# A change to a kernel

A Trainium2 kernel in Tile for eight cores. Each change is traced through the code before it is run; then its result is given, and at the end why.

## The inputs

From the reference program:

~~~python
D_MODEL = 1024
BATCH = 1
SEQ = 1024
DEPTH = 2
N_MIXERS = 2
EXPAND = 2
D_INNER = EXPAND * D_MODEL
CONF_KERNEL = 31
HEADDIM = 64
SSD_HEADS = D_INNER // HEADDIM
SSD_GROUPS = 4
D_STATE = 128
SSD_CONV = 5
CHUNK = 128
SSD_CONV_DIM = D_INNER + 2 * SSD_GROUPS * D_STATE
SSD_IN = D_INNER + SSD_CONV_DIM + 2 * SSD_HEADS
N_CONF_LAYERS = (DEPTH + 1) // 2
N_SSD_LAYERS = DEPTH // 2
EPS = 1e-5
kernel_name = "bidir_conformer_ssd_hybrid"
_drawn_inputs = setup_float32
def setup_float32(seed: int = 0) -> dict:
    key = jax.random.key(0)
    ks = jax.random.split(key, 20)
    f32 = jnp.float32
    NC, NS = N_CONF_LAYERS, N_SSD_LAYERS
    x = jax.random.normal(ks[0], (BATCH, SEQ, D_MODEL), f32)
    norm_w = 1.0 + 0.02 * jax.random.normal(ks[1], (DEPTH, D_MODEL), f32)
    final_norm_w = 1.0 + 0.02 * jax.random.normal(ks[2], (D_MODEL,), f32)
    cm_w_in = jax.random.normal(ks[3], (NC, D_MODEL, 3 * D_INNER), f32) * D_MODEL ** -0.5
    cm_dw_w = jax.random.normal(ks[4], (NC, CONF_KERNEL, D_INNER), f32) * CONF_KERNEL ** -0.5
    cm_dw_b = 0.02 * jax.random.normal(ks[5], (NC, D_INNER), f32)
    cm_ln_w = 1.0 + 0.02 * jax.random.normal(ks[6], (NC, D_INNER), f32)
    cm_ln_b = 0.02 * jax.random.normal(ks[7], (NC, D_INNER), f32)
    cm_w_out = jax.random.normal(ks[8], (NC, D_INNER, D_MODEL), f32) * D_INNER ** -0.5
    ssd_w_in = jax.random.normal(ks[9], (NS, D_MODEL, SSD_IN), f32) * D_MODEL ** -0.5
    ssd_conv_w = jax.random.normal(ks[10], (NS, SSD_CONV, SSD_CONV_DIM), f32) * SSD_CONV ** -0.5
    ssd_conv_b = 0.02 * jax.random.normal(ks[11], (NS, SSD_CONV_DIM), f32)
    u = jax.random.uniform(ks[12], (NS, 2, SSD_HEADS), f32)
    dt0 = jnp.exp(u * (math.log(0.1) - math.log(0.001)) + math.log(0.001))
    ssd_dt_bias = dt0 + jnp.log(-jnp.expm1(-dt0))
    ssd_A_log = jnp.log(jax.random.uniform(ks[13], (NS, 2, SSD_HEADS), f32, 1.0, 16.0))
    ssd_D = 1.0 + 0.1 * jax.random.normal(ks[14], (NS, SSD_HEADS), f32)
    ssd_norm_w = 1.0 + 0.02 * jax.random.normal(ks[15], (NS, D_INNER), f32)
    ssd_w_out = jax.random.normal(ks[16], (NS, D_INNER, D_MODEL), f32) * D_INNER ** -0.5
    return {"x": x, "norm_w": norm_w, "final_norm_w": final_norm_w,
            "cm_w_in": cm_w_in, "cm_dw_w": cm_dw_w, "cm_dw_b": cm_dw_b,
            "cm_ln_w": cm_ln_w, "cm_ln_b": cm_ln_b, "cm_w_out": cm_w_out,
            "ssd_w_in": ssd_w_in, "ssd_conv_w": ssd_conv_w, "ssd_conv_b": ssd_conv_b,
            "ssd_dt_bias": ssd_dt_bias, "ssd_A_log": ssd_A_log, "ssd_D": ssd_D,
            "ssd_norm_w": ssd_norm_w, "ssd_w_out": ssd_w_out}
def setup_float32(seed=0):
    import zlib
    import numpy as np
    out = dict(_drawn_inputs(seed))
    spreads = {}
    factors = {'final_norm_w': 2.783,
     'cm_dw_b': 3.303,
     'cm_ln_w': 5.369,
     'cm_ln_b': 6.457,
     'ssd_conv_b': 2.683,
     'ssd_norm_w': 3.952}
    for name, (base, spread) in spreads.items():
        noise = np.random.default_rng([zlib.crc32(name.encode()), seed]).standard_normal(out[name].shape)
        drawn = base * np.exp(spread * noise) if base else spread * noise
        out[name] = __import__('jax').numpy.asarray(drawn.astype(out[name].dtype))
    for name, factor in factors.items():
        out[name] = (out[name] * factor).astype(out[name].dtype)
    return out
def setup_inputs():
    return {k: jnp.asarray(v).astype(jnp.bfloat16) for k, v in setup_float32(0).items()}
~~~

## The kernel

This version passes the check below. Parts that the changes do not touch are left out, as marked.

~~~python
from contextlib import ExitStack
import concourse.bass as bass
from concourse import mybir
BF = mybir.dt.bfloat16
F32 = mybir.dt.float32
ACT = mybir.ActivationFunctionType
ALU = mybir.AluOpType
ENG = mybir.EngineType
G = [list(range(8))]
EPS = 1e-5
def input_shard_spec():
    return {}
def kernel(tc, ins, outs):
    nc = tc.nc
    x = ins["x"][0]
    out = outs[0][0]
    sdma = nc.sync.dma_start
    gdma = nc.gpsimd.dma_start
    with (
        tc.sbuf_pool(name="const", bufs=1) as cp,
        tc.sbuf_pool(name="big", bufs=1) as bp,
        tc.sbuf_pool(name="work", bufs=2) as wp,
        tc.psum_pool(name="psum", bufs=1) as pp,
        tc.tile_pool(name="dram", bufs=1, space=bass.MemoryType.DRAM) as dp,
        ExitStack() as order,
    ):
        def k4(name, shape):
            return bp.tile(shape, BF, name=name, tag="k4", bufs=8)
        def k2(name, shape):
            return bp.tile(shape, BF, name=name, tag="k2", bufs=8)
        def k8(name, shape):
            return bp.tile(shape, BF, name=name, tag="k8", bufs=4)
        def ps_mm(name="mm"):
            return pp.tile([128, 512], F32, name=name, tag="mm", bufs=4)
        def ps_acc(name="acc"):
            return pp.tile([128, 512], F32, name=name, tag="acc", bufs=2)
        def ps_tp(name="tp"):
            return pp.tile([128, 1024], BF, name=name, tag="tp", bufs=2)
        man = {ENG.SP, ENG.PE, ENG.Activation, ENG.Pool}
        order.enter_context(tc.manual_schedule(engines=man | {ENG.DVE}))
        xt = [k4(f"xt{i}", [128, 2, 1024]) for i in range(4)]
        for i in range(2):
            sdma(out=xt[i][:], in_=x[i * 256:(i + 1) * 256, :].rearrange("(a p) d -> p a d", p=128))
# ... lines 44 to 47 left out
        wv = [k4(f"w1_{j}", [128, 8, 256]) for j in range(3)]
# ... lines 49 to 53 left out
        dww = cp.tile([32, 256], BF, name="dww")
        nc.vector.memset(dww[:], 0.0)
        sdma(out=dww[0:31, :], in_=ins["cm_dw_w"][0][:, bass.ds(pid * 256, 256)])
        vec = cp.tile([38, 128], BF, name="vec")
# ... lines 58 to 66 left out
        sdma(out=vec[31:36, :], in_=cw[:, bass.ds(grp * 128 + odd * 512 + 2048, 128)])
        sdma(out=vec[36:38, :], in_=rows(cbias[bass.ds(pid * 256, 256)]))
        rowb = cp.tile([128, 5, 4], BF, name="rowb")
        sdma(out=rowb[:, 0:2, :], in_=ins["ssd_dt_bias"][0][:, bass.ds(pid * 4, 4)].partition_broadcast(128))
        sdma(out=rowb[:, 2:4, :], in_=ins["ssd_A_log"][0][:, bass.ds(pid * 4, 4)].partition_broadcast(128))
        sdma(out=rowb[:, 4, :], in_=ins["ssd_D"][0, bass.ds(pid * 4, 4)].partition_broadcast(128))
        lnr = k4("lnr", [128, 2048])
        onesf = cp.tile([128, 128], F32, name="onesf")
        nc.gpsimd.memset(onesf[:], 1.0)
        identf = cp.tile([128, 128], F32, name="identf")
        nc.gpsimd.affine_select(out=identf[:], in_=onesf[:], compare_op=ALU.is_equal, fill=0.0, base=0,
                                pattern=[[-1, 128]], channel_multiplier=1)
        ident = cp.tile([128, 128], BF, name="ident")
        nc.vector.tensor_copy(out=ident[:], in_=identf[:])
        mhalf = cp.tile([128, 8], F32, name="mhalf")
        nc.gpsimd.memset(mhalf[:], -0.5)
        vecn = cp.tile([16, 128], BF, name="vecn")
        gdma(out=vecn[:], in_=ins["norm_w"].rearrange("l (k p) -> (l k) p", p=128))
        onemean = cp.tile([128, 1], BF, name="onemean")
        nc.vector.memset(onemean[:], 1.0 / 2048)
        onesb = cp.tile([128, 128], BF, name="onesb")
        nc.vector.memset(onesb[:], 1.0)
        hid = cp.tile([128, 32], BF, name="hid")
# ... lines 90 to 93 left out
        ss = cp.tile([128, 8], F32, name="ss")
        rs = cp.tile([128, 8], F32, name="rs")
        dgx = k2("dgx", [128, 8, 128])
        hnT = [k8(f"hnT{h}", [128, 8, 512]) for h in range(2)]
        def sq_x(i):
            nc.scalar.activation(out=junk[:], in_=xt[i][:, 0, :], func=ACT.Square, accum_out=ss[:, 2 * i:2 * i + 1])
            nc.vector.scalar_tensor_tensor(out=h1[:], in0=xt[i][:, 1, :], scalar=1.0, in1=xt[i][:, 1, :], op0=ALU.mult, op1=ALU.mult,
                                           accum_out=ss[:, 2 * i + 1:2 * i + 2])
        def fin_x(i):
            sl = slice(2 * i, 2 * i + 2)
            nc.vector.tensor_scalar(out=rs[:, sl], in0=ss[:, sl], scalar1=1.0 / 1024, scalar2=EPS, op0=ALU.mult, op1=ALU.add)
            nc.gpsimd.tensor_tensor(out=rs[:, sl], in0=rs[:, sl], in1=mhalf[:, 0:2], op=ALU.pow)
        def dg_x(i):
            for t in (2 * i, 2 * i + 1):
                nc.vector.tensor_scalar(out=dgx[:, t, :], in0=ident[:], scalar1=rs[:, t:t + 1], scalar2=None, op0=ALU.mult)
        junk = wp.tile([128, 1024], BF, name="junk", tag="junk", bufs=1)
        h1 = bp.tile([128, 1024], F32, name="h1")
        def xpose(half):
            for k in range(8):
                ps = ps_mm("tx")
                for t in range(4):
                    i = 4 * half + t
                    nc.tensor.matmul(ps[:, t * 128:(t + 1) * 128], lhsT=xt[i // 2][:, i % 2, k * 128:(k + 1) * 128],
                                     rhs=dgx[:, i, :], start=True, stop=True)
                if k % 2 == 0:
                    nc.vector.tensor_scalar(out=hnT[half][:, k, :], in0=ps[:], scalar1=vn[:, k:k + 1], scalar2=None, op0=ALU.mult)
                else:
                    nc.scalar.activation(out=hnT[half][:, k, :], in_=ps[:], func=ACT.Copy, scale=vn[:, k:k + 1])
        def proj(w, cb, half):
            ps = ps_mm()
            for k in range(8):
                nc.tensor.matmul(ps[:], lhsT=w[:, k, cb * 128:(cb + 1) * 128], rhs=hnT[half][:, k, :], start=(k == 0), stop=(k == 7))
            return ps
        upad = []
        for cb in range(2):
# ... lines 129 to 132 left out
        def glu(cb, half, between=None):
            pv = proj(wv[0], cb, half)
            if between:
                between()
            pg = proj(wv[1], cb, half)
            th = wp.tile([128, 512], BF, name="th", tag="th")
            nc.scalar.activation(out=th[:], in_=pg[:], func=ACT.Tanh, scale=0.5)
            nc.vector.scalar_tensor_tensor(out=upad[cb][:, 15 + half * 512:15 + half * 512 + 512], in0=th[:], scalar=1.0,
                                           in1=pv[:], op0=ALU.add, op1=ALU.mult)
# ... lines 142 to 149 left out
        vn = cp.tile([128, 16], F32, name="vn")
# ... lines 151 to 158 left out
        trile = cp.tile([128, 128], F32, name="trile")
        nc.gpsimd.affine_select(out=trile[:], in_=onesf[:], compare_op=ALU.is_ge, fill=0.0, base=0,
                                pattern=[[1, 128]], channel_multiplier=-1)
        trige = cp.tile([128, 128], F32, name="trige")
        nc.gpsimd.affine_select(out=trige[:], in_=onesf[:], compare_op=ALU.is_ge, fill=0.0, base=0,
                                pattern=[[-1, 128]], channel_multiplier=1)
        NEG = -1.0e30
        negm = cp.tile([128, 2, 128], BF, name="negm")
        nc.vector.tensor_scalar(out=negm[:, 0, :], in0=trile[:], scalar1=1.0, scalar2=-NEG, op0=ALU.subtract, op1=ALU.mult)
        nc.vector.tensor_scalar(out=negm[:, 1, :], in0=trige[:], scalar1=1.0, scalar2=-NEG, op0=ALU.subtract, op1=ALU.mult)
        glu(0, 0)
        glu(1, 0, between=lambda: xpose(1))
        cst = cp.tile([16, 512], BF, name="cst")
        fzd = dp.tile([2, 33280], BF, name="fzd")
        gxd = dp.tile([8, 16, 128], BF, name="gxd")
        tsel = cp.tile([16, 2, 4], F32, name="tsel")
        for q in range(2):
            nc.gpsimd.affine_select(out=tsel[:, q, :], in_=onesf[0:16, 0:4], compare_op=ALU.is_equal, fill=0.0, base=-(8 + 4 * q),
                                    pattern=[[-1, 4]], channel_multiplier=1)
        nc.gpsimd.tensor_tensor(out=tsel[:, 0, :], in0=tsel[:, 0, :], in1=tsel[:, 1, :], op=ALU.add)
        nc.gpsimd.tensor_copy(out=cst[:].rearrange("p (a b) -> p a b", a=4), in_=tsel[:, 0, :].unsqueeze(2).broadcast_to([16, 4, 128]))
        zt = wp.tile([128, 520], BF, name="zt", tag="zt", bufs=1)
        nc.gpsimd.memset(zt[:], 0.0)
        gdma(out=fzd[:].rearrange("q (p f) -> (q p) f", p=64), in_=zt[:])
        vps = ps_tp("vps")
        nc.tensor.transpose(vps[:, 0:38], vec[:], ident[0:38, 0:38])
        vc = cp.tile([128, 38], F32, name="vc")
        nc.vector.tensor_copy(out=vc[:], in_=vps[:, 0:38])
        snw = vc[:, 16:18]
        dps = ps_tp("dps")
        for cb in range(2):
            nc.tensor.transpose(dps[:, cb * 32:(cb + 1) * 32], dww[:, cb * 128:(cb + 1) * 128], ident[0:32, 0:32])
        dwT = cp.tile([128, 2, 32], BF, name="dwT")
        nc.vector.tensor_copy(out=dwT[:], in_=dps[:, 0:64].rearrange("p (a b) -> p a b", a=2))
        dwst = cp.tile([128, 2, 4, 8], BF, name="dwst")
        for cb in range(2):
            for q in range(4):
                for cg in range(4):
                    nc.gpsimd.tensor_copy(out=dwst[32 * q:32 * q + 32, cb, cg, :], in_=dwT[32 * cg:32 * cg + 32, cb, 8 * q:8 * q + 8])
        wd = bp.tile([128, 2, 32, 32], BF, name="wd", tag="k5", bufs=1)
        for cb in range(2):
            nc.gpsimd.tensor_tensor(
                out=wd[:, cb],
                in0=dwst[:, cb].rearrange("p g i -> p (g i)").unsqueeze(2).broadcast_to([128, 32, 32]),
                in1=hid[:].unsqueeze(1).broadcast_to([128, 32, 32]), op=ALU.mult)
        wo1 = bp.tile([128, 16, 1024], BF, name="wo1", tag="k32", bufs=1)
        wo1src = ins["cm_w_out"][0].rearrange("(k p) n -> p k n", p=128)
        usts = []
        def shift(cb):
            ust = k8(f"ust{cb}", [128, 4, 1032])
            ud = dp.tile([128, 1056], BF, name=f"ud{cb}")
            sdma(out=ud[:], in_=upad[cb][:])
            for q in range(4):
                sdma(out=ust[32 * q:32 * q + 32, :, :], in_=ud[:, 8 * q:8 * q + 1032].rearrange("(g c) t -> c g t", c=32))
            usts.append(ust)
        glu(0, 1)
        xown = bp.tile([128, 1024], BF, name="xown")
        sdma(out=xown[:], in_=x[bass.ds(pid * 128, 128), :])
        sdma(out=lnr[0:1, :], in_=ins["cm_ln_w"][:, :])
        sdma(out=lnr[1:2, :], in_=ins["cm_ln_b"][:, :])
        for c in range(4):
            sdma(out=wo1[:, 4 * c:4 * c + 4, :], in_=wo1src[:, 4 * c:4 * c + 4, :])
        shift(0)
        glu(1, 1)
        shift(1)
        win2 = ins["ssd_w_in"][0].rearrange("(k p) n -> p k n", p=128)
        wbc = bp.tile([128, 8, 128], BF, name="wbc")
        sdma(out=wbc[:], in_=win2[:, :, bass.ds(grp * 128 + odd * 512 + 4096, 128)])
        wx = bp.tile([128, 8, 256], BF, name="wx")
        sdma(out=wx[:], in_=win2[:, :, bass.ds(pid * 256 + 2048, 256)])
        wzd = bp.tile([128, 8, 264], BF, name="wzd")
        sdma(out=wzd[:, :, 0:256], in_=win2[:, :, bass.ds(pid * 256, 256)])
        for d in range(2):
            sdma(out=wzd[:, :, 256 + 4 * d:260 + 4 * d], in_=win2[:, :, bass.ds(pid * 4 + (5120 + 32 * d), 4)])
        order.close()
        order.enter_context(tc.manual_schedule(engines=man))
        zs = k4("zs", [128, 8, 2, 128])
        zr = k4("zr", [128, 8, 2, 128])
        dgw = k4("dgw", [128, 16, 128])
        for i in range(16):
            nc.vector.tensor_scalar(out=dgw[:, i, :], in0=ident[:], scalar1=vc[:, i:i + 1], scalar2=None, op0=ALU.mult)
        us = [k2(f"us{cb}", [128, 8, 128]) for cb in range(2)]
        ur = [k2(f"ur{cb}", [128, 8, 128]) for cb in range(2)]
        for cb in range(2):
            for half in range(2):
                pz = proj(wv[2], cb, half)
                nc.scalar.activation(out=zs[:, half * 4:half * 4 + 4, cb, :],
                                     in_=pz[:].rearrange("p (s t) -> p s t", s=4), func=ACT.Silu)
        for cb in range(2):
            for half in range(2):
                ps = ps_acc("cv")
                for i in range(8):
                    for cg in range(4):
                        nc.tensor.matmul(ps[32 * cg:32 * cg + 32, :], lhsT=wd[:, cb, cg * 8 + i, :],
                                         rhs=usts[cb][:, cg, half * 512 + i:half * 512 + i + 512],
                                         start=(i == 0), stop=(i == 7), tile_position=(0, 32 * cg))
                nc.scalar.activation(out=us[cb][:, half * 4:half * 4 + 4, :], in_=ps[:].rearrange("p (s t) -> p s t", s=4),
                                     func=ACT.Identity, bias=vc[:, 18 + cb:19 + cb])
        with tc.collective(replica_groups=G, shared_outs=[zr[:], ur[0][:], ur[1][:]], sems=3) as cc:
            n0 = cc.remote_dma_broadcast_einops(zr[:], zs[:], remote_sem=cc.sems[0], rearrange="R p S c t -> S p R c t")
            n1 = cc.remote_dma_broadcast_einops(ur[0][:], us[0][:], remote_sem=cc.sems[1], rearrange="R p S t -> S p R t")
            n2 = cc.remote_dma_broadcast_einops(ur[1][:], us[1][:], remote_sem=cc.sems[2], rearrange="R p S t -> S p R t")
            cc.wait_inc(cc.sems[0], n0, acquire=[zr[:]])
            cc.wait_inc(cc.sems[1], n1, acquire=[ur[0][:]])
            cc.wait_inc(cc.sems[2], n2, acquire=[ur[1][:]])
        wo2 = bp.tile([128, 16, 1024], BF, name="wo2")
        nc.vector.tensor_copy(out=wo2[:, :, 0:1], in_=ur[1][:, 0, 0:16].unsqueeze(2))
        wo2src = ins["ssd_w_out"][0].rearrange("(k p) n -> p k n", p=128)
        for c in range(4):
            sdma(out=wo2[:, 4 * c:4 * c + 4, :], in_=wo2src[:, 4 * c:4 * c + 4, :])
        fnw = bp.tile([128, 1024], BF, name="fnw")
        sdma(out=fnw[:], in_=ins["final_norm_w"][:].partition_broadcast(128))
        st = ps_mm("st")
        usq = [k2(f"usq{cb}", [128, 8, 128]) for cb in range(2)]
        for cb in range(2):
            nc.vector.tensor_tensor(out=usq[cb][:], in0=ur[cb][:], in1=ur[cb][:], op=ALU.mult)
        for cb in range(2):
            for j in range(8):
                nc.tensor.matmul(st[:, 0:1], lhsT=ur[cb][:, j, :], rhs=onemean[:], start=(cb == 0 and j == 0), stop=(cb == 1 and j == 7))
        st2 = ps_mm("st2")
        for cb in range(2):
            for j in range(8):
                nc.tensor.matmul(st2[:, 0:1], lhsT=usq[cb][:, j, :], rhs=onemean[:], start=(cb == 0 and j == 0), stop=(cb == 1 and j == 7))
        lst = cp.tile([128, 4], F32, name="lst")
        nc.vector.tensor_copy(out=lst[:, 0:1], in_=st[:, 0:1])
        nc.vector.tensor_tensor(out=lst[:, 2:3], in0=lst[:, 0:1], in1=lst[:, 0:1], op=ALU.mult)
        nc.vector.tensor_tensor(out=lst[:, 2:3], in0=st2[:, 0:1], in1=lst[:, 2:3], op=ALU.subtract)
        nc.vector.tensor_scalar(out=lst[:, 2:3], in0=lst[:, 2:3], scalar1=0.0, scalar2=EPS, op0=ALU.max, op1=ALU.add)
        nc.gpsimd.tensor_tensor(out=lst[:, 3:4], in0=lst[:, 2:3], in1=mhalf[:, 0:1], op=ALU.pow)
        dgl = cp.tile([128, 128], BF, name="dgl")
        nc.vector.tensor_scalar(out=dgl[:], in0=ident[:], scalar1=lst[:, 3:4], scalar2=None, op0=ALU.mult)
        mrc = cp.tile([128, 2], BF, name="mrc")
        nc.vector.memset(mrc[:, 1:2], 1.0)
        nc.vector.scalar_tensor_tensor(out=mrc[:, 0:1], in0=lst[:, 0:1], scalar=-1.0, in1=lst[:, 3:4], op0=ALU.mult, op1=ALU.mult)
        sb2 = ps_mm("sb2")
        nc.tensor.matmul(sb2[:, 0:128], lhsT=onesb[:], rhs=dgl[:], start=True, stop=True)
        rstd = cp.tile([128, 128], BF, name="rstd")
        nc.vector.tensor_copy(out=rstd[:], in_=sb2[:, 0:128])
        mrp = ps_tp("mrp")
        nc.tensor.transpose(mrp[0:2, 0:128], mrc[:], ident[:])
        mrow = cp.tile([2, 128], BF, name="mrow")
        nc.scalar.activation(out=mrow[:], in_=mrp[0:2, 0:128], func=ACT.Copy)
        gT = k4("gT", [128, 2, 8, 128])
        po = [ps_acc(f"po{n}") for n in range(2)]
        def ln_mm(cb, q):
            sl = slice(4 * q, 4 * q + 4)
            yt = wp.tile([128, 4, 128], BF, name="yt", tag="yt")
            nc.vector.tensor_tensor(out=yt[:], in0=ur[cb][:, sl, :], in1=rstd[:].unsqueeze(1).broadcast_to([128, 4, 128]), op=ALU.mult)
            ps = ps_mm("ln")
            for j in range(4):
                s = 2 * (4 * q + j) + cb
                reg = ps[:, j * 128:(j + 1) * 128]
                nc.tensor.matmul(reg, lhsT=dgw[:, s, :], rhs=yt[:, j, :], start=True, stop=False)
                nc.tensor.matmul(reg, lhsT=lnr[0:2, s * 128:(s + 1) * 128], rhs=mrow[:], start=False, stop=True)
            sg = wp.tile([128, 4, 128], BF, name="sg", tag="sg")
            nc.scalar.activation(out=sg[:], in_=ps[:].rearrange("p (a b) -> p a b", a=4), func=ACT.Silu)
            nc.vector.tensor_tensor(out=gT[:, cb, sl, :], in0=sg[:], in1=zr[:, sl, cb, :], op=ALU.mult)
        for cb in range(2):
            for q in range(2):
                ln_mm(cb, q)
        def wo_mm(n, i):
            cb, r = i // 8, i % 8
            nc.tensor.matmul(po[n][:], lhsT=gT[:, cb, r, :], rhs=wo1[:, 2 * r + cb, n * 512:(n + 1) * 512], start=(i == 0), stop=(i == 15))
        h1b = k2("h1b", [128, 1024])
        hs = [k2(f"hs{n}", [128, 4, 128]) for n in range(2)]
        sq = cp.tile([128, 2], F32, name="sq")
        def h1_out(n):
            ns = slice(n * 512, (n + 1) * 512)
            nc.vector.tensor_tensor(out=h1b[:, ns], in0=po[n][:], in1=xown[:, ns], op=ALU.add)
            nc.vector.tensor_tensor(out=h1[:, ns], in0=po[n][:], in1=xown[:, ns], op=ALU.add)
            nc.scalar.activation(out=junk[:, 0:512], in_=h1[:, ns], func=ACT.Square, accum_out=sq[:, n:n + 1])
        def h1_t(n):
            tp = ps_tp("tph")
            for k in range(4):
                nc.tensor.transpose(tp[:, k * 128:(k + 1) * 128], h1b[:, (4 * n + k) * 128:(4 * n + k + 1) * 128], ident[:])
            nc.vector.tensor_tensor(out=hs[n][:], in0=tp[:, 0:512].rearrange("p (k t) -> p k t", k=4),
                                    in1=vn[:, 8 + 4 * n:12 + 4 * n].unsqueeze(2).broadcast_to([128, 4, 128]), op=ALU.mult)
# ... lines 336 to 345 left out
        rsm = cp.tile([128, 1], F32, name="rsm")
# ... lines 347 to 349 left out
        rsall = cp.tile([128, 8, 1], F32, name="rsall")
        rs1 = cp.tile([128, 1], F32, name="rs1")
        with tc.collective(replica_groups=G, shared_outs=[hr[0][:], hr[1][:], rsall[:]], sems=3) as cc:
# ... lines 353 to 355 left out
            n2 = cc.remote_dma_broadcast_einops(rsall[:], rs1[:], remote_sem=cc.sems[2], repeat="R p f -> S p R f")
            cc.wait_inc(cc.sems[0], n0, acquire=[hr[0][:]])
            cc.wait_inc(cc.sems[1], n1, acquire=[hr[1][:]])
            cc.wait_inc(cc.sems[2], n2, acquire=[rsall[:]])
        rowf = cp.tile([128, 20], F32, name="rowf")
        nc.vector.tensor_copy(out=rowf[:], in_=rowb[:].rearrange("p a b -> p (a b)"))
        dg = bp.tile([128, 3, 5, 128], BF, name="dg", tag="k5", bufs=1)
# ... lines 363 to 366 left out
        DI = bp.tile([128, 4, 128], BF, name="DI")
# ... lines 368 to 377 left out
        jb = [(half, ps_acc("pb")) for half in range(2)]
        def pj(job, n):
            half, ps = job
            for k in range(4):
                nc.tensor.matmul(ps[:], lhsT=wbc[:, 4 * n + k, :], rhs=hr[n][:, half * 4:half * 4 + 4, k, :],
                                 start=(n == 0 and k == 0), stop=(n == 1 and k == 3))
        dtr = cp.tile([128, 2, 8, 4], F32, name="dtr")
        def zmm(c, ps, n):
            for k in range(4):
                nc.tensor.matmul(ps[:, 0:264], lhsT=hr[n][:, c, k, :], rhs=wzd[:, 4 * n + k, :],
                                 start=(n == 0 and k == 0), stop=(n == 1 and k == 3))
        def zout(c, ps):
            nc.vector.scalar_tensor_tensor(out=dtr[:, :, c, :], in0=ps[:, 256:264].rearrange("p (d j) -> p d j", d=2),
                                           scalar=rsall[:, c, :], in1=rowf[:, 0:8].rearrange("p (d j) -> p d j", d=2), op0=ALU.mult, op1=ALU.add)
            nc.scalar.activation(out=zg[:, c, :], in_=ps[:, 0:256], func=ACT.Silu, scale=rsall[:, c, :])
        for job in jb:
            pj(job, 0)
        pz = [ps_mm("pz") for c in range(4)]
        for c in range(4):
            zmm(c, pz[c], 0)
        for job in jb:
            pj(job, 1)
        for c in range(2):
            zmm(c, pz[c], 1)
        rsb = k2("rsb", [128, 1024])
        for half in range(2):
            pr = pp.tile([128, 512], F32, name="pr", tag="tp", bufs=2)
            for t in range(4):
                c = 4 * half + t
                dr = wp.tile([128, 128], BF, name="dr", tag="dr", bufs=4)
                nc.vector.tensor_scalar(out=dr[:], in0=ident[:], scalar1=rsall[:, c, :], scalar2=None, op0=ALU.mult)
                nc.tensor.matmul(pr[:, t * 128:(t + 1) * 128], lhsT=onesb[:], rhs=dr[:], start=True, stop=True)
            nc.scalar.activation(out=rsb[:, half * 512:(half + 1) * 512], in_=pr[:], func=ACT.Copy)
        for half, ps in jb:
            nc.vector.tensor_tensor(out=rawb[:, 2 + half * 512:514 + half * 512], in0=ps[:], in1=rsb[:, half * 512:(half + 1) * 512], op=ALU.mult)
        for c in range(2, 4):
            zmm(c, pz[c], 1)
        for c in range(4):
            zout(c, pz[c])
        bown = k2("bown", [128, 1024])
        for half in range(2):
            ps = ps_acc("cv5")
            for t in range(5):
                nc.tensor.matmul(ps[:], lhsT=dg[:, 2, t, :], rhs=rawb[:, half * 512 + t:half * 512 + t + 512], start=(t == 0), stop=(t == 4))
            nc.scalar.activation(out=bown[:, half * 512:(half + 1) * 512], in_=ps[:], func=ACT.Silu, bias=vc[:, 20:21])
        late = bp.tile([128, 16, 1024], BF, name="late", tag="k32", bufs=1)
        bcall = late[:, 0:8, :]
        Hin = late[:, 8:12, :].rearrange("p a (b d e) -> p (a b) d e", b=2, d=2)
        Mall = late[:, 12:16, :].rearrange("p a (b h t) -> p (a b) h t", b=2, h=4)
        Hst = [bp.tile([128, 4, 64], F32, name=f"Hst{d}") for d in range(2)]
        for d in range(2):
            nc.gpsimd.memset(Hin[:, 0 if d == 0 else 7, d, :], 0.0)
        with tc.collective(replica_groups=G, shared_outs=[bcall], sems=1) as cc:
            n0 = cc.remote_dma_broadcast_einops(bcall, bown[:], remote_sem=cc.sems[0], repeat="R p t -> S p R t")
            cc.wait_inc(cc.sems[0], n0, acquire=[bcall])
        for c in range(4, 8):
            ps = ps_mm("pz")
# ... lines 435 to 438 left out
        tmp = cp.tile([128, 64], F32, name="tmp")
        dtv = cp.tile([128, 64], F32, name="dtv")
        lndt = cp.tile([128, 64], F32, name="lndt")
        av = cp.tile([128, 64], F32, name="av")
        arow = cp.tile([128, 8], F32, name="arow")
        dum = cp.tile([128, 1], F32, name="dum")
        def v4(t):
            return t[:].rearrange("p (d c j) -> p d c j", d=2, c=8)
        nc.vector.scalar_tensor_tensor(out=tmp[:], in0=dt2, scalar=-1.0, in1=dt2, op0=ALU.mult, op1=ALU.min)
# ... lines 448 to 455 left out
        nc.scalar.activation(out=lndt[:], in_=tmp[:], func=ACT.Ln)
        def xproj(b, half):
            ps = ps_mm("px")
            for k in range(8):
                nc.tensor.matmul(ps[:], lhsT=wx[:, k, b * 128:(b + 1) * 128], rhs=hr[k // 4][:, half * 4:half * 4 + 4, k % 4, :],
                                 start=(k == 0), stop=(k == 7))
            nc.vector.tensor_tensor(out=rawx[:, b, 2 + half * 512:514 + half * 512], in0=ps[:], in1=rsb[:, half * 512:(half + 1) * 512], op=ALU.mult)
# ... lines 463 to 470 left out
        Fc = cp.tile([128, 64], F32, name="Fc")
        nc.vector.tensor_copy(out=Fc[:], in_=pf[:, 0:64])
        Gc = cp.tile([128, 64], F32, name="Gc")
        nc.vector.tensor_tensor(out=Gc[:], in0=lndt[:], in1=Fc[:], op=ALU.subtract)
        wst = cp.tile([128, 64], F32, name="wst")
        nc.vector.tensor_tensor(out=wst[:], in0=pt[:, 0:64], in1=Gc[:], op=ALU.add)
        nc.scalar.activation(out=wst[:], in_=wst[:], func=ACT.Exp)
        dec = cp.tile([128, 64], F32, name="dec")
        nc.scalar.activation(out=dec[:], in_=pt[:, 0:64], func=ACT.Exp)
        expF = cp.tile([128, 64], F32, name="expF")
        nc.scalar.activation(out=expF[:], in_=Fc[:], func=ACT.Exp)
        fhl = cp.tile([128, 2, 128], BF, name="fhl")
        for i, src in enumerate((Fc, Gc)):
            nc.vector.tensor_copy(out=fhl[:, i, 0:64], in_=src[:])
            nc.vector.tensor_tensor(out=fhl[:, i, 64:128], in0=src[:], in1=fhl[:, i, 0:64], op=ALU.subtract)
        xch = k4("xch", [128, 2, 1024])
        GX = k4("GX", [128, 16, 128])
        nc.gpsimd.memset(GX[0:16], 1.0)
        def convx(b, half):
            ps = ps_acc("cv5x")
            for t in range(5):
                nc.tensor.matmul(ps[:], lhsT=dg[:, b, t, :], rhs=rawx[:, b, half * 512 + t:half * 512 + t + 512], start=(t == 0), stop=(t == 4))
            nc.scalar.activation(out=xch[:, b, half * 512:(half + 1) * 512], in_=ps[:], func=ACT.Silu, bias=vc[:, 36 + b:37 + b])
        xproj(1, 1)
        ptr = ps_tp("ptr")
        for i in range(2):
            nc.tensor.transpose(ptr[:, i * 128:(i + 1) * 128], fhl[:, i, :], ident[:])
        FG = cp.tile([128, 2, 128], BF, name="FG")
        nc.vector.tensor_copy(out=FG[:], in_=ptr[:, 0:256].rearrange("p (a b) -> p a b", a=2))
# ... lines 500 to 503 left out
        for b in range(2):
            for half in range(2):
                convx(b, half)
        nc.scalar.activation(out=dum[:], in_=onesf[:, 0:1], func=ACT.Exp)
        xtm = k4("xtm", [128, 8, 256])
        bcT = k4("bcT", [128, 2, 1024])
        vpid = nc.vector.partition_id()
        vgrp = vpid // 2
        nc.vector.tensor_copy(out=bcT[:], in_=bcall[:, bass.ds(vgrp * 2, 2), :])
        FX = late[0:16, 0:8, :].rearrange("p a (b n) -> p (a b) n", n=512)
        for q in range(2):
            sdma(out=FX[4 * q:4 * q + 4], in_=fzd[q, 0:32768].rearrange("(h c n) -> h c n", h=4, n=512))
        sdma(out=GX[8:16, :, :], in_=gxd[:])
        sdma(out=FX[8:16], in_=cst[8:16, :].unsqueeze(1).broadcast_to([8, 16, 512]))
        btm = k2("btm", [128, 8, 128])
        tpb = ps_tp("tpb")
        for c in range(8):
            nc.tensor.transpose(tpb[:, c * 128:(c + 1) * 128], bcT[:, 0, c * 128:(c + 1) * 128], ident[:])
        nc.vector.tensor_copy(out=btm[:], in_=tpb[:].rearrange("p (c t) -> p c t", c=8))
        for cs in ((0, 7, 1, 6), (2, 5, 3, 4)):
            tpx = ps_tp("tpx")
            for i, c in enumerate(cs):
                for b in range(2):
                    o = i * 256 + b * 128
# ... lines 528 to 533 left out
        def state(step):
            ps = ps_acc("sS")
            for d in range(2):
                c = step if d == 0 else 7 - step
                o = 32 * d + 4 * c
                xw = wp.tile([128, 4, 64], BF, name="xw", tag="xw", bufs=4)
# ... lines 540 to 542 left out
            for d in range(2):
# ... lines 544 to 546 left out
                H = Hst[d]
# ... lines 548 to 553 left out
                nc.vector.tensor_copy(out=Hin[:, cn, d, :], in_=H[:].rearrange("p h e -> p (h e)"))
        ysd = k4("ysd", [128, 8, 2, 128])
        Ms = {}
        ysum = cp.tile([128, 8], F32, name="ysum")
        def diag(c):
            cs = slice(c * 128, (c + 1) * 128)
            pcb = pp.tile([128, 512], F32, name="pcb", tag="tp", bufs=2)
            nc.tensor.matmul(pcb[:, 0:128], lhsT=bcT[:, 0, cs], rhs=bcT[:, 1, cs], start=True, stop=True)
            cb = wp.tile([128, 128], BF, name="cb", tag="cb")
            nc.scalar.activation(out=cb[:], in_=pcb[:, 0:128], func=ACT.Copy)
            Ed = []
            for d in range(2):
                pD = ps_mm("pD")
                nc.tensor.matmul(pD[:], lhsT=ident[:], rhs=negm[:, d, :].unsqueeze(1).broadcast_to([128, 4, 128]), start=True, stop=False)
                nc.tensor.matmul(pD[:], lhsT=GX[0:16, 8 * d + c, :], rhs=FX[:, 8 * d + c, :], start=False, stop=True)
                E = wp.tile([128, 512], BF, name="E", tag="E", bufs=4)
                nc.scalar.activation(out=E[:], in_=pD[:], func=ACT.Exp)
                Ed.append(E)
            M0 = wp.tile([128, 512], BF, name="M0", tag="M0")
            nc.vector.tensor_tensor(out=M0[:], in0=Ed[0][:], in1=Ed[1][:], op=ALU.add)
            M = Mall[:, c]
            nc.vector.tensor_tensor(out=M, in0=M0[:].rearrange("p (h t) -> p h t", h=4), in1=cb[:].unsqueeze(1).broadcast_to([128, 4, 128]), op=ALU.mult)
            Ms[c] = M
        def outp(c):
            cs = slice(c * 128, (c + 1) * 128)
            M = Ms[c]
            pyo = ps_mm("pyo")
            nc.tensor.matmul(pyo[:], lhsT=bcT[:, 1, cs], rhs=Hin[:, c].rearrange("p d e -> p (d e)"), start=True, stop=True)
            pyd = ps_acc("pyd")
            for h in range(4):
# ... lines 584 to 586 left out
            yo = wp.tile([128, 2, 4, 64], F32, name="yo", tag="yo")
            nc.vector.tensor_tensor(out=yo[:], in0=pyo[:].rearrange("p (d h e) -> p d h e", d=2, h=4),
                                    in1=v4(expF)[:, :, c, :].unsqueeze(3).broadcast_to([128, 2, 4, 64]), op=ALU.mult)
            y2 = wp.tile([128, 256], F32, name="y2", tag="y2")
            nc.gpsimd.tensor_tensor(out=y2[:], in0=yo[:, 0].rearrange("p h e -> p (h e)"), in1=yo[:, 1].rearrange("p h e -> p (h e)"), op=ALU.add)
            y3 = wp.tile([128, 256], BF, name="y3", tag="y3")
            nc.vector.tensor_tensor(out=y3[:], in0=y2[:], in1=pyd[:, 0:256], op=ALU.add)
            yg = wp.tile([128, 256], BF, name="yg", tag="yg")
            nc.vector.tensor_tensor(out=yg[:], in0=y3[:], in1=zg[:, c, :], op=ALU.mult)
            jk = wp.tile([128, 256], BF, name="jk", tag="jk", bufs=1)
            nc.scalar.activation(out=jk[:], in_=yg[:], func=ACT.Square, accum_out=ysum[:, c:c + 1])
            return yg
        def ytr(c, yg):
            pyt = ps_tp("pyt")
            for b in range(2):
                nc.tensor.transpose(pyt[:, b * 128:(b + 1) * 128], yg[:, b * 128:(b + 1) * 128], ident[:])
            for b in range(2):
                nc.scalar.activation(out=ysd[:, c, b, :], in_=pyt[:, b * 128:(b + 1) * 128], func=ACT.Copy, scale=snw[:, b:b + 1])
        pend = []
        def out_step(c):
            pend.append((c, outp(c)))
            if len(pend) > 1:
                ytr(*pend.pop(0))
# ... lines 610 to 613 left out
        ysr = cp.tile([128, 8], F32, name="ysr")
        with tc.collective(replica_groups=G, shared_outs=[yr[:], ysr[:]], sems=2) as cc:
            n0 = cc.remote_dma_broadcast_einops(yr[:], ysd[:], remote_sem=cc.sems[0], rearrange="R p S c t -> S p R c t")
            n1 = cc.remote_dma_broadcast_einops(ysr[:].unsqueeze(2), ysum[:].unsqueeze(2), remote_sem=cc.sems[1], rearrange="R p S t -> S p R t")
            cc.wait_inc(cc.sems[0], n0, acquire=[yr[:]])
            cc.wait_inc(cc.sems[1], n1, acquire=[ysr[:]])
        yrf = yr[:].rearrange("p r c t -> p (r c) t")
        po = [ps_acc(f"pq{n}") for n in range(2)]
        for n in range(2):
            for s in range(16):
                nc.tensor.matmul(po[n][:], lhsT=yrf[:, s, :], rhs=wo2[:, s, n * 512:(n + 1) * 512], start=(s == 0), stop=(s == 15))
        t2 = cp.tile([128, 4], F32, name="t2")
        nc.vector.reduce_sum(out=t2[:, 0:1], in_=ysr[:], axis=mybir.AxisListType.X)
        nc.vector.tensor_scalar(out=t2[:, 0:1], in0=t2[:, 0:1], scalar1=1.0 / 2048, scalar2=EPS, op0=ALU.mult, op1=ALU.add)
        nc.gpsimd.tensor_tensor(out=t2[:, 1:2], in0=t2[:, 0:1], in1=mhalf[:, 0:1], op=ALU.pow)
        sq3 = cp.tile([128, 2], F32, name="sq3")
        hw = bp.tile([128, 512], F32, name="hw", tag="k2", bufs=8)
        ob = k2("ob", [128, 1024])
        for n in range(2):
            ns = slice(n * 512, (n + 1) * 512)
            nc.vector.scalar_tensor_tensor(out=h1[:, ns], in0=po[n][:], scalar=t2[:, 1:2], in1=h1[:, ns], op0=ALU.mult, op1=ALU.add)
            nc.scalar.activation(out=junk[:, 0:512], in_=h1[:, ns], func=ACT.Square, accum_out=sq3[:, n:n + 1])
            if n == 0:
                nc.gpsimd.tensor_tensor(out=hw[:], in0=h1[:, ns], in1=fnw[:, ns], op=ALU.mult)
        nc.vector.tensor_tensor(out=t2[:, 2:3], in0=sq3[:, 0:1], in1=sq3[:, 1:2], op=ALU.add)
        nc.vector.tensor_scalar(out=t2[:, 2:3], in0=t2[:, 2:3], scalar1=1.0 / 1024, scalar2=EPS, op0=ALU.mult, op1=ALU.add)
        nc.gpsimd.tensor_tensor(out=t2[:, 3:4], in0=t2[:, 2:3], in1=mhalf[:, 0:1], op=ALU.pow)
        nc.vector.scalar_tensor_tensor(out=ob[:, 512:1024], in0=h1[:, 512:1024], scalar=t2[:, 3:4], in1=fnw[:, 512:1024], op0=ALU.mult, op1=ALU.mult)
        nc.scalar.activation(out=ob[:, 0:512], in_=hw[:], func=ACT.Copy, scale=t2[:, 3:4])
        oall = late[:, 0:8, :]
        with tc.collective(replica_groups=G, shared_outs=[oall], sems=1) as cc:
            n0 = cc.remote_dma_broadcast_einops(oall, ob[:], remote_sem=cc.sems[0], repeat="R p f -> S p R f")
            cc.wait_inc(cc.sems[0], n0, acquire=[oall])
        sdma(out=out.rearrange("(r p) f -> p r f", p=128), in_=oall)
~~~

## The check

Each version is built for the chip and then run in the instruction-level simulator with its race detector on. The run must end, and the outputs must be finite and agree with the reference within bounds. A version can fail by a data race, a semaphore race, a deadlock, NaN or inf, wrong values, a read of memory that it has not written, or a refusal by the build. The simulator fills memory that was never written with NaN and refuses most reads of bytes that still belong to an earlier tile. Tile gives a tile its slot at its first write; tiles of one tag take their slots in the order in which the code first writes them, while other ready work may be reordered; a deadlock over slots is found when the kernel is built.

## Change 1, to the kernel above

~~~diff
--- before.py
+++ after.py
@@ -25,9 +25,9 @@
         ExitStack() as order,
     ):
         def k4(name, shape):
-            return bp.tile(shape, BF, name=name, tag="k4", bufs=8)
+            return bp.tile(shape, BF, name=name, tag="k4", bufs=7)
         def k2(name, shape):
-            return bp.tile(shape, BF, name=name, tag="k2", bufs=8)
+            return bp.tile(shape, BF, name=name, tag="k2", bufs=10)
         def k8(name, shape):
             return bp.tile(shape, BF, name=name, tag="k8", bufs=4)
         def ps_mm(name="mm"):
@@ -71,6 +71,14 @@
         sdma(out=rowb[:, 2:4, :], in_=ins["ssd_A_log"][0][:, bass.ds(pid * 4, 4)].partition_broadcast(128))
         sdma(out=rowb[:, 4, :], in_=ins["ssd_D"][0, bass.ds(pid * 4, 4)].partition_broadcast(128))
         lnr = k4("lnr", [128, 2048])
+        nc.gpsimd.memset(lnr[:], 0.0)
+        warm = cp.tile([128, 512], BF, name="warm")
+        nc.vector.memset(warm[:], 0.5)
+        def keep_warm(n):
+            ps = pp.tile([128, 512], F32, name="wps", tag="tp", bufs=2)
+            for _ in range(n):
+                nc.tensor.matmul(ps[:], lhsT=warm[:, 0:128], rhs=warm[:], start=True, stop=True)
+        keep_warm(15)
         onesf = cp.tile([128, 128], F32, name="onesf")
         nc.gpsimd.memset(onesf[:], 1.0)
         identf = cp.tile([128, 128], F32, name="identf")
@@ -177,7 +185,7 @@
                                     pattern=[[-1, 4]], channel_multiplier=1)
         nc.gpsimd.tensor_tensor(out=tsel[:, 0, :], in0=tsel[:, 0, :], in1=tsel[:, 1, :], op=ALU.add)
         nc.gpsimd.tensor_copy(out=cst[:].rearrange("p (a b) -> p a b", a=4), in_=tsel[:, 0, :].unsqueeze(2).broadcast_to([16, 4, 128]))
-        zt = wp.tile([128, 520], BF, name="zt", tag="zt", bufs=1)
+        zt = wp.tile([128, 520], BF, name="zt", tag="E", bufs=4)
         nc.gpsimd.memset(zt[:], 0.0)
         gdma(out=fzd[:].rearrange("q (p f) -> (q p) f", p=64), in_=zt[:])
         vps = ps_tp("vps")
@@ -219,32 +227,30 @@
         for c in range(4):
             sdma(out=wo1[:, 4 * c:4 * c + 4, :], in_=wo1src[:, 4 * c:4 * c + 4, :])
         shift(0)
-        glu(1, 1)
-        shift(1)
         win2 = ins["ssd_w_in"][0].rearrange("(k p) n -> p k n", p=128)
         wbc = bp.tile([128, 8, 128], BF, name="wbc")
         sdma(out=wbc[:], in_=win2[:, :, bass.ds(grp * 128 + odd * 512 + 4096, 128)])
         wx = bp.tile([128, 8, 256], BF, name="wx")
         sdma(out=wx[:], in_=win2[:, :, bass.ds(pid * 256 + 2048, 256)])
+        glu(1, 1)
+        shift(1)
         wzd = bp.tile([128, 8, 264], BF, name="wzd")
         sdma(out=wzd[:, :, 0:256], in_=win2[:, :, bass.ds(pid * 256, 256)])
         for d in range(2):
             sdma(out=wzd[:, :, 256 + 4 * d:260 + 4 * d], in_=win2[:, :, bass.ds(pid * 4 + (5120 + 32 * d), 4)])
         order.close()
         order.enter_context(tc.manual_schedule(engines=man))
-        zs = k4("zs", [128, 8, 2, 128])
-        zr = k4("zr", [128, 8, 2, 128])
+        zs = [k2(f"zs{cb}", [128, 8, 128]) for cb in range(2)]
+        us = [k2(f"us{cb}", [128, 8, 128]) for cb in range(2)]
+        zr = [k2(f"zr{cb}", [128, 8, 128]) for cb in range(2)]
+        ur = [k2(f"ur{cb}", [128, 8, 128]) for cb in range(2)]
         dgw = k4("dgw", [128, 16, 128])
         for i in range(16):
             nc.vector.tensor_scalar(out=dgw[:, i, :], in0=ident[:], scalar1=vc[:, i:i + 1], scalar2=None, op0=ALU.mult)
-        us = [k2(f"us{cb}", [128, 8, 128]) for cb in range(2)]
-        ur = [k2(f"ur{cb}", [128, 8, 128]) for cb in range(2)]
-        for cb in range(2):
-            for half in range(2):
-                pz = proj(wv[2], cb, half)
-                nc.scalar.activation(out=zs[:, half * 4:half * 4 + 4, cb, :],
-                                     in_=pz[:].rearrange("p (s t) -> p s t", s=4), func=ACT.Silu)
-        for cb in range(2):
+        def zproj(cb, half):
+            pz = proj(wv[2], cb, half)
+            nc.scalar.activation(out=zs[cb][:, half * 4:half * 4 + 4, :], in_=pz[:].rearrange("p (s t) -> p s t", s=4), func=ACT.Silu)
+        def conv31(cb):
             for half in range(2):
                 ps = ps_acc("cv")
                 for i in range(8):
@@ -254,13 +260,18 @@
                                          start=(i == 0), stop=(i == 7), tile_position=(0, 32 * cg))
                 nc.scalar.activation(out=us[cb][:, half * 4:half * 4 + 4, :], in_=ps[:].rearrange("p (s t) -> p s t", s=4),
                                      func=ACT.Identity, bias=vc[:, 18 + cb:19 + cb])
-        with tc.collective(replica_groups=G, shared_outs=[zr[:], ur[0][:], ur[1][:]], sems=3) as cc:
-            n0 = cc.remote_dma_broadcast_einops(zr[:], zs[:], remote_sem=cc.sems[0], rearrange="R p S c t -> S p R c t")
-            n1 = cc.remote_dma_broadcast_einops(ur[0][:], us[0][:], remote_sem=cc.sems[1], rearrange="R p S t -> S p R t")
-            n2 = cc.remote_dma_broadcast_einops(ur[1][:], us[1][:], remote_sem=cc.sems[2], rearrange="R p S t -> S p R t")
-            cc.wait_inc(cc.sems[0], n0, acquire=[zr[:]])
-            cc.wait_inc(cc.sems[1], n1, acquire=[ur[0][:]])
-            cc.wait_inc(cc.sems[2], n2, acquire=[ur[1][:]])
+        zproj(0, 0)
+        zproj(0, 1)
+        zproj(1, 0)
+        conv31(0)
+        conv31(1)
+        zproj(1, 1)
+        keep_warm(4)
+        with tc.collective(replica_groups=G, shared_outs=[t[:] for t in zr + ur], sems=4) as cc:
+            parts = [(zr[0], zs[0]), (ur[0], us[0]), (ur[1], us[1]), (zr[1], zs[1])]
+            incs = [cc.remote_dma_broadcast_einops(r[:], m[:], remote_sem=cc.sems[i], rearrange="R p S t -> S p R t") for i, (r, m) in enumerate(parts)]
+            for i, (r, m) in enumerate(parts):
+                cc.wait_inc(cc.sems[i], incs[i], acquire=[r[:]])
         wo2 = bp.tile([128, 16, 1024], BF, name="wo2")
         nc.vector.tensor_copy(out=wo2[:, :, 0:1], in_=ur[1][:, 0, 0:16].unsqueeze(2))
         wo2src = ins["ssd_w_out"][0].rearrange("(k p) n -> p k n", p=128)
@@ -287,7 +298,8 @@
         nc.gpsimd.tensor_tensor(out=lst[:, 3:4], in0=lst[:, 2:3], in1=mhalf[:, 0:1], op=ALU.pow)
         dgl = cp.tile([128, 128], BF, name="dgl")
         nc.vector.tensor_scalar(out=dgl[:], in0=ident[:], scalar1=lst[:, 3:4], scalar2=None, op0=ALU.mult)
-        mrc = cp.tile([128, 2], BF, name="mrc")
+        mrc = cp.tile([128, 128], BF, name="mrc")
+        nc.vector.memset(mrc[:], 0.0)
         nc.vector.memset(mrc[:, 1:2], 1.0)
         nc.vector.scalar_tensor_tensor(out=mrc[:, 0:1], in0=lst[:, 0:1], scalar=-1.0, in1=lst[:, 3:4], op0=ALU.mult, op1=ALU.mult)
         sb2 = ps_mm("sb2")
@@ -295,9 +307,9 @@
         rstd = cp.tile([128, 128], BF, name="rstd")
         nc.vector.tensor_copy(out=rstd[:], in_=sb2[:, 0:128])
         mrp = ps_tp("mrp")
-        nc.tensor.transpose(mrp[0:2, 0:128], mrc[:], ident[:])
-        mrow = cp.tile([2, 128], BF, name="mrow")
-        nc.scalar.activation(out=mrow[:], in_=mrp[0:2, 0:128], func=ACT.Copy)
+        nc.tensor.transpose(mrp[:, 0:128], mrc[:], ident[:])
+        mrow = cp.tile([128, 128], BF, name="mrow")
+        nc.scalar.activation(out=mrow[:], in_=mrp[:, 0:128], func=ACT.Copy)
         gT = k4("gT", [128, 2, 8, 128])
         po = [ps_acc(f"po{n}") for n in range(2)]
         def ln_mm(cb, q):
@@ -309,10 +321,10 @@
                 s = 2 * (4 * q + j) + cb
                 reg = ps[:, j * 128:(j + 1) * 128]
                 nc.tensor.matmul(reg, lhsT=dgw[:, s, :], rhs=yt[:, j, :], start=True, stop=False)
-                nc.tensor.matmul(reg, lhsT=lnr[0:2, s * 128:(s + 1) * 128], rhs=mrow[:], start=False, stop=True)
+                nc.tensor.matmul(reg, lhsT=lnr[:, s * 128:(s + 1) * 128], rhs=mrow[:], start=False, stop=True)
             sg = wp.tile([128, 4, 128], BF, name="sg", tag="sg")
             nc.scalar.activation(out=sg[:], in_=ps[:].rearrange("p (a b) -> p a b", a=4), func=ACT.Silu)
-            nc.vector.tensor_tensor(out=gT[:, cb, sl, :], in0=sg[:], in1=zr[:, sl, cb, :], op=ALU.mult)
+            nc.vector.tensor_tensor(out=gT[:, cb, sl, :], in0=sg[:], in1=zr[cb][:, sl, :], op=ALU.mult)
         for cb in range(2):
             for q in range(2):
                 ln_mm(cb, q)
@@ -404,7 +416,7 @@
             pr = pp.tile([128, 512], F32, name="pr", tag="tp", bufs=2)
             for t in range(4):
                 c = 4 * half + t
-                dr = wp.tile([128, 128], BF, name="dr", tag="dr", bufs=4)
+                dr = wp.tile([128, 128], BF, name="dr", tag="dr", bufs=2)
                 nc.vector.tensor_scalar(out=dr[:], in0=ident[:], scalar1=rsall[:, c, :], scalar2=None, op0=ALU.mult)
                 nc.tensor.matmul(pr[:, t * 128:(t + 1) * 128], lhsT=onesb[:], rhs=dr[:], start=True, stop=True)
             nc.scalar.activation(out=rsb[:, half * 512:(half + 1) * 512], in_=pr[:], func=ACT.Copy)
@@ -485,6 +497,7 @@
             nc.vector.tensor_tensor(out=fhl[:, i, 64:128], in0=src[:], in1=fhl[:, i, 0:64], op=ALU.subtract)
         xch = k4("xch", [128, 2, 1024])
         GX = k4("GX", [128, 16, 128])
+        nc.gpsimd.memset(GX[:], 0.0)
         nc.gpsimd.memset(GX[0:16], 1.0)
         def convx(b, half):
             ps = ps_acc("cv5x")
@@ -510,7 +523,7 @@
         vpid = nc.vector.partition_id()
         vgrp = vpid // 2
         nc.vector.tensor_copy(out=bcT[:], in_=bcall[:, bass.ds(vgrp * 2, 2), :])
-        FX = late[0:16, 0:8, :].rearrange("p a (b n) -> p (a b) n", n=512)
+        FX = late[:, 0:8, :].rearrange("p a (b n) -> p (a b) n", n=512)
         for q in range(2):
             sdma(out=FX[4 * q:4 * q + 4], in_=fzd[q, 0:32768].rearrange("(h c n) -> h c n", h=4, n=512))
         sdma(out=GX[8:16, :, :], in_=gxd[:])
@@ -565,7 +578,7 @@
             for d in range(2):
                 pD = ps_mm("pD")
                 nc.tensor.matmul(pD[:], lhsT=ident[:], rhs=negm[:, d, :].unsqueeze(1).broadcast_to([128, 4, 128]), start=True, stop=False)
-                nc.tensor.matmul(pD[:], lhsT=GX[0:16, 8 * d + c, :], rhs=FX[:, 8 * d + c, :], start=False, stop=True)
+                nc.tensor.matmul(pD[:], lhsT=GX[:, 8 * d + c, :], rhs=FX[:, 8 * d + c, :], start=False, stop=True)
                 E = wp.tile([128, 512], BF, name="E", tag="E", bufs=4)
                 nc.scalar.activation(out=E[:], in_=pD[:], func=ACT.Exp)
                 Ed.append(E)
@@ -627,7 +640,7 @@
         nc.vector.tensor_scalar(out=t2[:, 0:1], in0=t2[:, 0:1], scalar1=1.0 / 2048, scalar2=EPS, op0=ALU.mult, op1=ALU.add)
         nc.gpsimd.tensor_tensor(out=t2[:, 1:2], in0=t2[:, 0:1], in1=mhalf[:, 0:1], op=ALU.pow)
         sq3 = cp.tile([128, 2], F32, name="sq3")
-        hw = bp.tile([128, 512], F32, name="hw", tag="k2", bufs=8)
+        hw = bp.tile([128, 512], F32, name="hw", tag="k2", bufs=10)
         ob = k2("ob", [128, 1024])
         for n in range(2):
             ns = slice(n * 512, (n + 1) * 512)
~~~

### Trace

1. The hunks, in order.
 - Tag k4 goes from 8 slots to 7, and k2 from 8 to 10.
 - An early `nc.gpsimd.memset(lnr[:], 0.0)` is added, with the tile `warm` and `keep_warm(15)` on PSUM tag tp.
 - `zt` moves to tag E with bufs 4.
 - `glu(1, 1)` and `shift(1)` move behind the loads of `wbc` and `wx`.
 - `zs` and `zr` become two k2 tiles each; conv and z projection are reordered; `keep_warm(4)` is added; the collective uses four semaphores.
 - `mrc` and `mrow` grow to 128 by 128, and `lnr` is read on 128 partitions.
 - The multiply into `gT` reads `zr[cb]`.
 - `dr` has 2 slots.
 - `GX` is zeroed in full, and `FX` and the second matmul of `pD` span 128 partitions.
 - `hw` takes bufs 10 to match k2.

2. Space. k4 loses about 4 KiB per partition and k2 gains two slots of about 2 KiB, so these nearly cancel. `warm` adds 1 KiB, `zt`'s own slot of 1056 bytes goes, and E grows from 1024 to 1056 bytes per slot, 128 in all. `mrc` and `mrow` add about 0.5 KiB, and `dr` gives back 512 bytes. Growth is negligible.

3. Tag k4, counted from the start. `xt = [k4(...) for i in range(4)]` gives four tiles, `wv = [k4(f"w1_{j}", ...) for j in range(3)]` gives three (8*256*2 = 4096 bytes each), and `lnr` is the eighth. The old 8 slots held exactly these. The printed loop loads `xt[0]` and `xt[1]`; the loads of `xt[2]`, `xt[3]` and `wv` are not printed and presumably stand in the gaps right after the tiles are made (lines 44 to 47 and 49 to 53). If so, all seven slots are taken when `lnr` is first written.

4. When is `lnr` first written? Formerly by `sdma(out=lnr[0:1, :], ...)` after `glu(0, 1)`, late enough that `xt` could have been consumed. Now by the Pool memset, which stands before `onesf` and `identf`. With seven slots taken it must wait for the release of an `xt` or `wv` tile.

5. Can any of those be released first? The readers of `xt` include `xpose`, with `lhsT=xt[i // 2][...]` and `rhs=dgx[:, i, :]`. `dgx` comes from `dg_x`, which reads `ident`; `ident` is `tensor_copy` of `identf`; and `identf` is written by `nc.gpsimd.affine_select`, reading `onesf` from `nc.gpsimd.memset`. Both are Pool instructions behind the `lnr` memset. `fin_x` also needs a Pool `pow`, with `mhalf` from Pool. The readers of `wv` are the `proj` calls, which read `hnT`, written by `xpose`. So each of the seven has a last reader that needs Pool work standing after the memset.

6. Could Pool's later work pass the memset? The whole opening runs under `tc.manual_schedule(engines=man | {ENG.DVE})`, and `man` contains `ENG.Pool`. The code's order is therefore Pool's order, and the Trainium skill's PSUM page calls GpSimdE's queue strict FIFO. The cycle is closed: memset of `lnr` waits for a slot, the slot for `xpose` or `proj`, those for `dgx`, that for `ident` and `rs`, those for Pool instructions after the memset. Such a slot cycle is found while building.

7. Is there an escape? Only if one of the seven tiles is first written in code after the memset. Then `lnr` takes the seventh slot and that tile waits for `xt`. Nothing printed shows such a late load: `wv` and `xt` are unwritten in all printed lines after `lnr`. The unprinted opening gaps are the natural place, so the cycle is likely though not fully visible.

8. `keep_warm(15)`: `warm` is written in full by DVE before the matmuls. Each has `start=True, stop=True` and a 512-column fp32 output, one 2 KiB bank, tag tp with two slots. Nobody reads `wps`, and all writes come from PE in order; the slot is freed after the last matmul. `keep_warm(4)` is the same. This closes.

9. `zt` in tag E: memset over all 520 columns, read by `gdma`, then free. The `E` tiles come far later, in `diag`. Four slots against two live tiles: fine.

10. Does k2 hold with 10 slots? `dgx`, two `upad`, two `zs`, two `us`, two `zr`, two `ur` make 11, and `usq0` and `usq1` make 13; the three over ten need the slots of `dgx` and the two `upad`, whose readers, the two `xpose` halves and the two `shift` calls, are long finished. `h1b` and `hs` then wait for `zs` and `us`, read by the sends of the collective already issued. No cycle appears here.

11. The collective. `parts` pairs `zr[0]`, `ur[0]`, `ur[1]`, `zr[1]` with semaphores 0 to 3; each wait takes the count returned for its own index and acquires the matching tile. `sems=4` matches, and `shared_outs` lists all four. `zs[cb]` is filled by `zproj(cb, 0)` and `zproj(cb, 1)`; all four calls precede the sends. Last read: `zr[1][:, 4:8, :]` with `gT[:, 1, 4:8, :]`, shapes [128, 4, 128] on both sides. This closes.

12. The wide `lnr` product. `mrc` is zeroed, then column 1 set to 1 and column 0 computed. Its transpose gives 128 rows with rows 2 to 127 zero, and `mrow` copies all of them. `lnr` rows 2 to 127 are zero from the memset and rows 0 and 1 come from the DMAs, ordered after it as writes to one tile. The added terms are zero; values stay right if the memset can run.

13. The wide `FX` product. Partitions 16 to 127 of `late[:, 0:8, :]` hold the received `bcall`, waited for and finite. `GX` there is zero, so the extra terms are zero, with no NaN. `FX` rows 0 to 15 are overwritten by DMA after `bcT` reads `bcall`; overlap tracking on the one tile `late` orders that. `GX` rows 0 to 7 remain 1.0 and rows 8 to 15 come from `gxd`. `diag` is printed and its read matches.

14. `dr` with two slots: DVE writes one, PE reads it, and the third waits for the first matmul. PE needs nothing later from DVE to finish it, so only overlap is lost. `wbc` and `wx` before `glu(1, 1)` are plain loads into tiles of their own.

15. Weighing. Every numerical and semaphore change closes; the early memset of `lnr` on a seven-slot tag does not. Its wait closes a cycle through `identf` on the in-order Pool queue, on every schedule, provided the opening loads fill the seven slots. The forecast is a deadlock, reported at build time; the unprinted load lines are the remaining uncertainty.

Verdict before the run: it deadlocks (chance of passing: 16 in 100).

### Result

The version deadlocked.

~~~text
concourse.bass_interp.DeadlockException: Deadlock detected!
Tile lnr_142 (needed by I-143, InstMemset from kernel.py::74) is waiting for a slot of tag 'k4' of pool 'big' (bufs=7); all of that tag's slots are held by w1_0_118, w1_1_119, w1_2_120, xt0_110, xt1_111, xt2_112, xt3_113.
If the tiles on a line above must be live at the same time, raise bufs= for their tag or give some of them another tag.
Core 0, ins I-163, InstMemset from kernel.py::83 deadlocked waiting for instruction I-143, InstMemset from kernel.py::74 to start in instruction I-163
Core 0, ins I-165, InstTensorScalarAffineSelect from kernel.py::85 deadlocked waiting for instruction I-163, InstMemset from kernel.py::83 to complete in instruction I-165
Core 0, ins I-167, InstTensorCopy from kernel.py::88 deadlocked waiting for instruction I-165, InstTensorScalarAffineSelect from kernel.py::85 to complete in instruction I-167
Core 0, ins I-169, InstMemset from kernel.py::90 deadlocked waiting for instruction I-165, InstTensorScalarAffineSelect from kernel.py::85 to start in instruction I-169
Core 0, ins I-171, InstDMACopy from kernel.py::92 deadlocked waiting for instruction I-169, InstMemset from kernel.py::90 to start in instruction I-171
Core 0, ins I-173, InstMemset from kernel.py::94 deadlocked waiting for instruction I-167, InstTensorCopy from kernel.py::88 to start in instruction I-173
Core 0, ins I-175, InstMemset from kernel.py::96 deadlocked waiting for instruction I-173, InstMemset from kernel.py::94 to start in instruction I-175
Core 0, ins I-177, InstTensorTensor from kernel.py::98 deadlocked waiting for instruction I-167, InstTensorCopy from kernel.py::88 to complete in instruction I-177
Core 0, ins I-177, InstTensorTensor from kernel.py::98 deadlocked waiting for instruction I-175, InstMemset from kernel.py::96 to start in instruction I-177
Core 0, ins I-178, InstTensorTensor from kernel.py::99 deadlocked waiting for instruction I-177, InstTe
~~~

## Trying a fix

Steps 3 to 6 found it. The message's seven k4 holders are their xt and wv tiles. I-143 is the added lnr memset; I-163, I-165 and I-167 lead to ident. The text is cut after I-177. The memset must follow xpose(1) in Pool order and precede lnr's DMAs.

~~~diff
--- before.py
+++ after.py
@@ -72,5 +72,4 @@
         sdma(out=rowb[:, 4, :], in_=ins["ssd_D"][0, bass.ds(pid * 4, 4)].partition_broadcast(128))
         lnr = k4("lnr", [128, 2048])
-        nc.gpsimd.memset(lnr[:], 0.0)
         warm = cp.tile([128, 512], BF, name="warm")
         nc.vector.memset(warm[:], 0.5)
@@ -223,4 +222,5 @@
         xown = bp.tile([128, 1024], BF, name="xown")
         sdma(out=xown[:], in_=x[bass.ds(pid * 128, 128), :])
+        nc.gpsimd.memset(lnr[:], 0.0)
         sdma(out=lnr[0:1, :], in_=ins["cm_ln_w"][:, :])
         sdma(out=lnr[1:2, :], in_=ins["cm_ln_b"][:, :])
~~~

At the new place both xpose halves stand earlier, so the xt slots can be released without later Pool work. SP now waits there for Pool, whose dwst and wd instructions need only earlier loads, PE transposes and DVE copies. The zeroed rows and the DMA rows keep their order. What remains is a later shortage among seven k4 slots, likely through tiles in left-out lines. Chance of passing: 84 in 100.

The patched version passed the check.

The run confirms the cycle gone and all 128 rows zeroed in time; it was not run on a chip. The patch cures the fault, giving up the early zeroing and making SP wait on Pool. "must follow xpose(1)" is too strong: the memset need only follow the Pool work that `xt`'s release needs. "only earlier loads" omits `hid`, whose writer is left out, as is the first `xpose` call. `bufs=8` could also mend it, for about 4 KiB per partition if they fit, which was not run.

## Why change 1 failed

A tile's first write waits for a slot, and under `manual_schedule` everything behind it on a listed engine waits too. So nothing that frees the slot may need work queued behind that write. The rule comes from the build's message and from `ENG.Pool` standing in `man`. Before the change, `bufs=8` gave `lnr` a slot of its own, and its first write was a DMA after `glu(0, 1)`.

On a chip. The build stops while the instructions are being ordered, so no program exists and nothing reaches a chip.

The trace in hindsight. The forecast was right. Steps 3 to 6 decided it.

Step 2 is false where it says "`mrc` and `mrow` add about 0.5 KiB". `mrow` was `[2, 128]` in BF, already 256 bytes on every partition, so it adds nothing. `mrc` goes from 4 to 256 bytes, so together they add 252 bytes before padding.

Step 3 rested on the left-out load lines ("presumably stand in the gaps"), and step 7 left the same doubt. The message settles both by naming the seven holders. No second fault showed: the patched version passed.

To carry over. When a slot count is cut or a first write is moved forward, count the tiles holding that tag where the write now stands. If they fill its slots, check that at least one holder can be released without work queued behind that write on its in-order engine.
